# A change to a kernel

A Trainium2 kernel in Tile. Each change is traced through the code before it is run; then its result is given, and at the end why.

## The inputs

From the reference program:

~~~python
D_MODEL = 2048
BATCH = 1
SEQ = 256
DEPTH = 1
HEAD_DIM = 128
SB_HEADS = 8
DSA_HEADS = 8
IDX_HEADS = 16
IDX_DIM = 64
TOPK_MAX = 256
D_FF = 5632
CONV_WIDTH = 3
Q_BLOCK = 128
ROPE_THETA = 10000.0
NORM_EPS = 1e-6
N_MOD = 6
SB_WIDTH = SB_HEADS * HEAD_DIM
DSA_WIDTH = DSA_HEADS * HEAD_DIM
IDX_Q_WIDTH = IDX_HEADS * IDX_DIM
IN_SPLIT_SIZES = (SB_WIDTH, SB_WIDTH, SB_WIDTH, DSA_WIDTH, DSA_WIDTH, DSA_WIDTH,
                  IDX_Q_WIDTH, IDX_DIM, IDX_HEADS, D_MODEL, D_MODEL)
IN_WIDTH = 3 * SB_WIDTH + 3 * DSA_WIDTH + IDX_Q_WIDTH + IDX_DIM + IDX_HEADS + 2 * D_MODEL
CHUNK = 64
N_MIXERS = 4
CONV_KERNEL = 31
LN_EPS = 1e-5
RWKV_HEAD_DIM = 64
RWKV_HEADS = D_MODEL // RWKV_HEAD_DIM
DECAY_LORA = 96
AAA_LORA = 96
GATE_LORA = 256
GN_EPS = 64e-5
SHORT_KERNEL = 3
FOX_HEAD_DIM = 128
FOX_HEADS = D_MODEL // FOX_HEAD_DIM
D_FF_2 = 4 * D_MODEL
RMS_EPS = 1e-6
_drawn_inputs = setup_inputs
def setup_inputs(seed=0):
    out = dict(first_inputs(seed))
    for name, value in second_inputs(seed + 1).items():
        if name != "x":
            out[name + "_2"] = value
    return out
def setup_inputs(seed=0):
    import zlib
    import numpy as np
    out = dict(_drawn_inputs(seed))
    spreads = {}
    factors = {'g_mix': 2.698,
     'g_ffn': 3.582,
     'conv_b': 7.138,
     'norm1_g_2': 4.522,
     'norm2_g_2': 3.437,
     'cc_b_in_2': 4.357,
     'cc_ln_g_2': 4.228,
     'cc_ln_b_2': 4.84,
     'cc_b_out_2': 2.899,
     'final_g_2': 8.16,
     'cc_dw_b_2': 6.233}
    for name, (base, spread) in spreads.items():
        noise = np.random.default_rng([zlib.crc32(name.encode()), seed]).standard_normal(out[name].shape)
        drawn = base * np.exp(spread * noise) if base else spread * noise
        out[name] = jnp.asarray(drawn.astype(out[name].dtype))
    for name, factor in factors.items():
        out[name] = (out[name] * factor).astype(out[name].dtype)
    return out
~~~

## The kernel

This version passes the check below. Parts that the changes do not touch are left out, as marked.

~~~python
from collections import deque
from contextlib import ExitStack
import numpy as np
import concourse.bass as bass
import concourse.tile as tile
from concourse import mybir
from concourse._compat import with_exitstack
F32 = mybir.dt.float32
FR = mybir.dt.float32r
I32 = mybir.dt.int32
AF = mybir.ActivationFunctionType
OP = mybir.AluOpType
AX = mybir.AxisListType
P = 128
S = 256
D = 2048
KD = D // P
# ... lines 18 to 26 left out
NEG = -1.0e30
GONE = -3.0e38
EPS = 1e-6
LN_EPS = 1e-5
MAGIC = 12582912.0
_VEC = [
    ("b_ada", 6 * KD), ("g_mix", KD), ("g_ffn", KD), ("g_final", KD), ("norm1", KD), ("norm2", KD), ("final", KD),
# ... lines 34 to 44 left out
VOFF, NVEC = _offsets(_VEC)
VOFF2, NVEC2 = _offsets(_VEC2)
C_ID, C_TRI, C_ONE, C_SBM, C_DSM, C_INV = 0, 128, 256, 384, 768, 1152
# ... lines 48 to 52 left out
def _constants():
# ... lines 54 to 58 left out
    sb = np.where(i[:, None] >= i[None, :], NEG, 0.0)
    ds = np.where(i[None, :] > i[:, None], NEG, 0.0)
    for o, m in ((C_SBM, sb), (C_DSM, ds)):
# ... lines 62 to 69 left out
    c[:, C_INV + 3] = np.pi / 2
    c[:, C_INV + 4:C_INV + 6] = -0.5
    return c
# ... lines 73 to 79 stand in the diff
    nc = tc.nc
    R = 6
    LA = 2
    WORK = 8
    keep = ctx.enter_context(tc.tile_pool(name="keep", bufs=1))
    raw_p = ctx.enter_context(tc.tile_pool(name="raw", bufs=R))
    wp = ctx.enter_context(tc.tile_pool(name="wp", bufs=LA + 1))
# ... lines 87 to 89 left out
    pg = ctx.enter_context(tc.tile_pool(name="pg", bufs=4, space=bass.MemoryType.PSUM))
    pa = ctx.enter_context(tc.tile_pool(name="pa", bufs=3, space=bass.MemoryType.PSUM))
    vec = keep.tile([P, NVEC], F32, name="vec")
    con = keep.tile([P, NCON], F32, name="con")
    xres = keep.tile([P, KD, S], F32, name="xres")
    mod = keep.tile([P, 6 * KD], F32, name="mod")
    part = keep.tile([P, 2, 6 * KD], F32, name="part")
    aff = keep.tile([P, 5, KD], F32, name="aff")
    small = keep.tile([P, 16 + 2 * KD], F32, name="small")
    posn = keep.tile([P, S], F32, tag="k1", name="posn")
    trig = keep.tile([P, 4, S], F32, name="trig")
    ident = con[:, C_ID:C_ID + P]
    tri = con[:, C_TRI:C_TRI + P]
    ones = con[:, C_ONE:C_ONE + P]
    ones1 = con[:, C_ONE:C_ONE + 1]
    two = {}
    def vcol(name, j):
        if name in VOFF:
            o = VOFF[name] + j
            return vec[:, o:o + 1]
        o = VOFF2[name] + j
        return two["v"][:, o:o + 1]
    def second_vectors():
        v = keep.tile([P, 2048], F32, tag="multi", name="vec2")
        two["v"] = v
        two["pairs"] = [v[:, 1024 + i * 512:1536 + i * 512].rearrange("p (a s) -> p a s", a=2) for i in range(2)]
        two["n"] = 0
        nc.sync.dma_start(out=v[:, 0:NVEC2], in_=t["vec2"])
    def pair_tile():
        two["n"] ^= 1
        return two["pairs"][two["n"]]
    def slot(n, name):
        return sp.tile([P, 8, S], F32, tag=f"s{n}", name=name)
    def abank(name):
        return pa.tile([P, 512], F32, tag="a", name=name)
    def sbank(name):
        return pa.tile([P, 512], F32, tag="st", name=name, bufs=1)
    def tmp(name, cols=384):
        return tp.tile([P, 384], F32, tag="t", name=name, bufs=6)[:, :cols]
    def tmp2(name, cols=384):
        return tp.tile([P, 384], F32, tag="t2", name=name, bufs=5)[:, :cols]
    items = []
    epi = deque()
    bg = deque()
# ... lines 134 to 136 left out
    gseq = [0]
    def issue(u):
        name, k = u
        r = raw_p.tile([P, 1024], F32, tag="raw", name="raw")
        nc.sync.dma_start(out=r, in_=t[name][k])
        raws[u] = r
    def split_w(it):
        r = raws[it.uses]
        it.hi = wp.tile([P, 1024], FR, tag="hi", name="hi")
        it.lo = wp.tile([P, 1024], FR, tag="lo", name="lo")
        nc.scalar.activation(it.hi, r, AF.Copy)
        eng = nc.gpsimd if it.uses[0] == "cc_in" else nc.vector
        eng.tensor_tensor(it.lo, r, it.hi.bitcast(F32), op=OP.subtract)
    class Pairs:
        def __init__(self, n):
            self.t = [None] * n
        def new(self, p):
            self.t[p] = xp.tile([P, 2, 2, S], FR, tag="xs", name="xs")
            return self.t[p]
        def get(self, k, part):
            return self.t[k // 2][:, part, k % 2, :]
# ... lines 158 to 206 stand in the diff
                epi.append((seq, post))
        for gi in range(ng):
            it = Item((w, g * ng + gi), split_w, lambda it, k0=gi * kpg: mm(it, k0))
            if prep:
                it.prep = lambda k0=gi * kpg: prep(k0 // 2)
            if gi == 0:
                it.barrier, it.also = barrier, hook
# ... lines 214 to 219 stand in the diff
            r = raws[u]
            nc.vector.scalar_tensor_tensor(r, r, 1.0, two["c"][:, half * 1024:(half + 1) * 1024],
                                           op0=OP.mult, op1=OP.mult, accum_out=part[:, half, n:n + 1])
        return u, add
    def ada_sum(a, b):
        x, y = a * KD, b * KD
        nc.vector.tensor_tensor(mod[:, x:y], part[:, 0, x:y], part[:, 1, x:y], op=OP.add)
        nc.vector.tensor_tensor(mod[:, x:y], mod[:, x:y], vec[:, VOFF["b_ada"] + x:VOFF["b_ada"] + y], op=OP.add)
    def spread(cols, name):
        ps = abank(name)
        for tb in range(2):
            nc.tensor.matmul(ps[:, tb * P:(tb + 1) * P], cols[:, tb:tb + 1].to_broadcast([P, P]), ident,
                             start=True, stop=True)
        return ps[:, 0:S]
    mh = keep.tile([P, 2], F32, name="mh")
    def rstd(sums, eps, o):
        v = small[:, o:o + 2]
        nc.vector.tensor_scalar(v, sums, 1.0 / D, eps, op0=OP.mult, op1=OP.add)
        nc.gpsimd.tensor_tensor(v, v, mh, op=OP.pow)
        return v
    class Stat:
        EARLY = KD - 4
        def __init__(self, gain=None):
# ... lines 243 to 245 left out
            self.acc = [keep.tile([P, S], F32, name="sqacc", tag=("sq", "k0")[i]) for i in range(self.c)]
            if gain:
                self.rhs = small[:, 16:16 + 2 * KD].rearrange("p (k c) -> p k c", c=2)
                g = vec[:, VOFF[gain]:VOFF[gain] + KD]
                nc.gpsimd.memset(self.rhs[:, :, 0], 1.0)
                nc.gpsimd.tensor_tensor(self.rhs[:, :, 1], g, g, op=OP.mult)
        def add(self, x):
# ... lines 253 to 255 left out
            if j >= self.EARLY:
                s = tmp("sq", S)
                nc.scalar.activation(s, x, AF.Square)
                def late():
                    for tb in range(2):
                        nc.tensor.matmul(self.ps[:, tb * c:(tb + 1) * c], s[:, tb * P:(tb + 1) * P],
                                         ones1 if c == 1 else self.rhs[:, j], start=False, stop=(j == KD - 1),
                                         skip_group_check=True)
                later.append(late)
                return
            for i in range(c):
                sc = 1.0 if i == 0 else vcol(self.gain, j)
                if j == 0:
                    nc.scalar.activation(self.acc[i], x, AF.Square, scale=sc)
                else:
                    s = tmp("sq", S)
                    nc.scalar.activation(s, x, AF.Square, scale=sc)
# ... lines 273 to 275 left out
        def early(self):
            self.ps = sbank("sums")
            for i in range(self.c):
                for tb in range(2):
                    o = tb * self.c + i
                    nc.tensor.matmul(self.ps[:, o:o + 1], self.acc[i][:, tb * P:(tb + 1) * P], ones1,
                                     start=(i == 0 and tb == 0), stop=False, skip_group_check=True)
        def sums(self, i=0):
            return self.ps[:, 0:2 * self.c].rearrange("p (t c) -> p t c", c=self.c)[:, :, i]
    def rope(dst, ps, which, then=None):
        w = tmp("swp", S)
        nc.scalar.activation(w[0:64], ps[64:128], AF.Copy)
        nc.scalar.activation(w[64:128], ps[0:64], AF.Copy)
        nc.vector.tensor_tensor(dst, ps, trig[:, 2 * which], op=OP.mult)
        def rest():
            nc.vector.tensor_tensor(w, w, trig[:, 2 * which + 1], op=OP.mult)
            nc.vector.tensor_tensor(dst, dst, w, op=OP.add)
            if then:
# ... lines 294 to 316 stand in the diff
        for w in range(2):
            ang = trig[:, 2 * w]
            n, mm = trig[:, 2 * w + 1], posn
            nc.gpsimd.tensor_scalar(ang, posf, con[:, C_INV + w:C_INV + w + 1], None, op0=OP.mult)
            nc.gpsimd.tensor_scalar(n, ang, float(1.0 / _TWO_PI), MAGIC, op0=OP.mult, op1=OP.add)
            nc.gpsimd.tensor_scalar(n, n, MAGIC, None, op0=OP.subtract)
            for part in (PI1, PI2, PI3):
# ... lines 324 to 343 stand in the diff
        nc.scalar.activation(a, ang, AF.Abs)
        nc.scalar.activation(s, ang, AF.Sin)
        nc.scalar.activation(trig[:, 2 * w], a, AF.Sin, scale=-1.0, bias=con[:, C_INV + 3:C_INV + 4])
        nc.gpsimd.tensor_scalar(trig[:, 2 * w + 1], s, con[:, C_INV + 2:C_INV + 3], None, op0=OP.mult)
    stage = {}
    def piped(first, second, n):
        begun = set()
        def begin(p):
            if p < n and p not in begun:
                begun.add(p)
                first(p)
        def prep(p):
            begin(p)
            if p == 0:
                second(p)
            begin(p + 1)
            if p:
                second(p)
        return prep
    def h_prep(A, B, ready=None):
        xs = Pairs(KD // 2)
        us = {}
        def first(p):
            if ready:
                ready(p)
            d = xs.new(p)
            rb = stage["r1"]
            us[p] = [tmp("hn", S) for _ in range(2)]
            for i, u in enumerate(us[p]):
                k = 2 * p + i
                nc.vector.scalar_tensor_tensor(u, xres[:, k], A[:, k:k + 1], rb, op0=OP.mult, op1=OP.mult)
                nc.scalar.activation(d[:, 0, i], u, AF.Identity, bias=B[:, k:k + 1])
        def second(p):
            d = xs.t[p]
            for i, u in enumerate(us.pop(p)):
# ... lines 379 to 381 left out
        return xs, piped(first, second, KD // 2 if not ready else 0) if not ready else (lambda p: (first(p), second(p)))
    def g_prep(A):
        xs = Pairs(KD // 2)
        us = {}
        def first(p):
            d = xs.new(p)
            rb = stage["r1"]
            us[p] = u = pair_tile()
            for i in range(2):
                k = 2 * p + i
                nc.vector.scalar_tensor_tensor(u[:, i], xres[:, k], A(k), rb, op0=OP.mult, op1=OP.mult)
            nc.scalar.activation(d[:, 0], u, AF.Copy)
        def second(p):
            d = xs.t[p]
            nc.vector.tensor_tensor(d[:, 1], us.pop(p), d[:, 0].bitcast(F32), op=OP.subtract)
# ... lines 397 to 404 stand in the diff
        k = slice(2 * p, 2 * p + 2)
        q = [x.rearrange("p (a k) -> p a k", a=6)[:, 0:2, k] for x in (mod, part[:, 0], part[:, 1],
                                                                      vec[:, VOFF["b_ada"]:VOFF["b_ada"] + 6 * KD])]
        nc.vector.tensor_tensor(q[0], q[1], q[2], op=OP.add)
        nc.vector.tensor_tensor(q[0], q[0], q[3], op=OP.add)
        nc.vector.scalar_tensor_tensor(aff[:, 0, k], mod[:, KD + 2 * p:KD + 2 * p + 2], 1.0,
                                       vec[:, VOFF["g_mix"] + 2 * p:VOFF["g_mix"] + 2 * p + 2],
# ... lines 412 to 420 stand in the diff
        kr = tmp2("kr", S)
        kie = keep.tile([P, S], F32, tag="k0", name="kie")
        kio = keep.tile([P, S], F32, tag="k1", name="kio")
        wi = keep.tile([P, 2, NIH], F32, name="wi")
        m["kie"], m["kio"], m["wi"] = kie, kio, wi
        m["score"] = keep.tile([P, 384], F32, name="score")
        wit = tmp2("wit", S)
        nc.scalar.activation(wit[0:32], ps[32:64], AF.Copy)
        nc.gpsimd.memset(kie, 0.0)
        nc.gpsimd.memset(kio, 0.0)
        def weights():
            pt = abank("wi")
            for tb in range(2):
                nc.tensor.matmul(pt[:, tb * 32:(tb + 1) * 32], wit[0:32, tb * P:(tb + 1) * P],
                                 ident[0:32, 0:32], start=True, stop=True)
                nc.vector.tensor_scalar(wi[:, tb], pt[:, tb * 32:tb * 32 + NIH], NIH ** -0.5, None, op0=OP.mult)
            for o in (0, 64):
                nc.scalar.activation(kie[o:o + 32], kr[o:o + 32], AF.Copy)
                nc.scalar.activation(kio[o + 32:o + 64], kr[o:o + 32], AF.Copy)
            for h in range(NIH + 1):
                bg.append(lambda h=h: idx_head(h))
            bg.append(lambda: topk(0, 0, P, 0, 4))
            bg.append(lambda: topk(1, P, 384, 0, 4))
            bg.append(lambda: topk(0, 0, P, 4, 8))
            bg.append(lambda: topk(1, P, 384, 4, 8))
            bg.append(select)
        rope(kr, ps, 1, then=lambda: later.append(weights))
    def idx_head(h):
        if h > 0:
# ... lines 450 to 452 left out
            for tb, (x, y) in enumerate(((0, P), (P, 384))):
                nc.vector.scalar_tensor_tensor(sc[:, x:y], r[:, x:y], m["wi"][:, tb, h - 1:h], base[:, x:y],
# ... lines 455 to 458 left out
        q = m["qi"][:, h // 2]
        ps = abank("idx")
        nc.tensor.matmul(ps[:, 0:P], q[:, 0:P], ki[:, 0:P], start=True, stop=True)
        nc.tensor.matmul(ps[:, P:384], q[:, P:S], ki, start=True, stop=True)
        m["rl"] = r = tmp("rl")
        nc.scalar.activation(r, ps[:, 0:384], AF.Relu, scale=0.125)
    def topk(tb, a, b, r0, r1):
        sc = m["score"][:, a:b]
        for _ in range(r0, r1):
# ... lines 468 to 470 left out
    def select():
        sc = m["score"]
        u = tmp("sel")
        nc.vector.tensor_scalar(u, sc, GONE, 1.0, op0=OP.is_equal, op1=OP.subtract)
# ... lines 475 to 496 stand in the diff
            q, k = m["qb"][:, h], m["kb"][:, h]
            ps = abank("lg")
            nc.tensor.matmul(ps[:, 0:P], q[:, 0:P], k[:, 0:P], start=True, stop=True)
            nc.tensor.matmul(ps[:, P:384], q[:, P:S], k, start=True, stop=True)
            l = tmp2("l")
            nc.vector.scalar_tensor_tensor(l, ps[:, 0:384], SC, m["score"], op0=OP.mult, op1=OP.add)
            mx = tp.tile([P, 6], F32, tag="mx", name="mx", bufs=3)
            for b, (x, y) in enumerate(((0, P), (P, 384))):
                nc.vector.tensor_reduce(mx[:, b:b + 1], l[:, x:y], axis=AX.X, op=OP.max, negate=True)
                nc.scalar.activation(l[:, x:y], l[:, x:y], AF.Exp, bias=mx[:, b:b + 1],
                                     accum_out=mx[:, 2 + b:3 + b])
            nc.vector.reciprocal(mx[:, 4:6], mx[:, 2:4])
            for b, (x, y) in enumerate(((0, P), (P, 384))):
                nc.vector.tensor_scalar(l[:, x:y], l[:, x:y], mx[:, 4 + b:5 + b], None, op0=OP.mult)
            m["p", h] = l
        return f
    def dsa_b(h):
        def f():
            l = m.pop(("p", h))
            ps = abank("pt")
            for b in range(3):
                nc.tensor.transpose(ps[:, b * P:(b + 1) * P], l[:, b * P:(b + 1) * P], ident)
            w = tmp2("pT")
            nc.scalar.activation(w, ps[:, 0:384], AF.Copy)
            m["pT", h] = w
        return f
    def dsa_c(h):
        def f():
# ... lines 525 to 531 stand in the diff
            nc.tensor.matmul(ps[:, P:S], v[:, 0, c], w[:, P:2 * P], start=True, stop=False)
            nc.tensor.matmul(ps[:, P:S], v[:, 1, c], w[:, 2 * P:384], start=False, stop=True)
            nc.scalar.activation(m["yb"][:, h], ps[:, 0:S], AF.Copy)
        return f
    def sb_a(h):
        def f():
            if h == 0:
                nc.scalar.preload_act_table_set("natural_log_exp_and_others")
            q, k = m["qa"][:, h], m["ka"][:, h]
            ps = abank("z")
            nc.tensor.matmul(ps[:, 0:S], k[:, 0:P], q, start=True, stop=True)
            nc.tensor.matmul(ps[:, S:384], k[:, P:S], q[:, P:S], start=True, stop=True)
            z = tmp2("z")
            nc.vector.scalar_tensor_tensor(z, ps[:, 0:384], SC, con[:, C_SBM:C_SBM + 384],
                                           op0=OP.mult, op1=OP.add)
            e = tmp("e")
            nc.scalar.activation(e, z, AF.Abs)
            nc.scalar.activation(e, e, AF.Exp, scale=-1.0)
            nc.scalar.activation(e, e, AF.Ln, bias=1.0)
            s = tmp2("sp")
            nc.vector.scalar_tensor_tensor(s, z, 0.0, e, op0=OP.max, op1=OP.add)
            m["z", h] = z, s
        return f
    def sb_b(h):
        def f():
            z, s = m.pop(("z", h))
            ps = abank("suf")
            nc.tensor.matmul(ps[:, 0:384], tri, s, start=True, stop=False)
            nc.tensor.matmul(ps[:, P:S], ones, s[:, S:384], start=False, stop=True)
            nc.vector.tensor_tensor(z, z, ps[:, 0:384], op=OP.subtract)
            nc.scalar.activation(z, z, AF.Exp)
            m["w", h] = z
        return f
    def sb_c(h):
        def f():
# ... lines 567 to 573 stand in the diff
            nc.tensor.matmul(ps[:, P:S], v[:, 1, c], w[:, S:384], start=False, stop=True)
            nc.scalar.activation(m["ya"][:, h], ps[:, 0:S], AF.Copy)
        return f
    def need(name):
        while name not in m:
            bg.popleft()()
    def chain(a, b, c, name):
        for i in range(H + 2):
            if i < H:
                bg.append(a(i))
            if 0 <= i - 1 < H:
                bg.append(b(i - 1))
            if 0 <= i - 2 < H:
                bg.append(c(i - 2))
        bg.append(lambda: m.setdefault(name, True))
# ... lines 589 to 595 stand in the diff
    def sigmoid(name, i):
        def f():
            g = m[f"{name}{i // 2}"][:, 4 * (i % 2):4 * (i % 2) + 4]
            nc.scalar.activation(g, g, AF.Sigmoid)
        return f
    def merge_a(j):
# ... lines 602 to 608 stand in the diff
        def f(outs):
            d = m[f"mg{j // 8}"][:, j % 8]
            u = tmp("mb", S)
            nc.vector.tensor_tensor(u, outs[j % 4], m[f"gb{j // 8}"][:, j % 8], op=OP.mult)
            later.append(lambda: nc.vector.tensor_tensor(d, d, u, op=OP.add))
        return f
    def y_prep(xs, name):
        def prep(p):
            split_x(xs.new(p), m[name][:, 2 * p:2 * p + 2])
        return prep
    def res_epi(j, gain):
        def f(outs):
            nc.vector.scalar_tensor_tensor(xres[:, j], outs[j % 4], gain(j), xres[:, j],
                                           op0=OP.mult, op1=OP.add)
            later.append(lambda st=stage["stats"]: st.add(xres[:, j]))
        return f
    def drain_bg():
        while bg:
            bg.popleft()()
    def new_stats(gain=None):
        stage["stats"] = Stat(gain)
    def fill_ada(first):
        left = deque((n, h) for n in range(2 * KD, 6 * KD) for h in range(2))
        total = len(left)
        span = len(items) - first - 36
        for i in range(first + 2, len(items)):
            while left and (total - len(left)) * span < (i - first - 2) * total:
                items[i].extra.append(ada(*left.popleft()))
# ... lines 637 to 672 stand in the diff
                 [gate_epi(f"{gn}{j // 8}", gslots[gn, j // 8], j) for j in range(4 * i, 4 * i + 4)])
    xs_a, xs_b = Pairs(4), Pairs(4)
    for i in range(4):
        js = range(4 * i, 4 * i + 4)
        at = len(items)
        gemm("w_a", i, H, xs_a, [merge_a(j) for j in js], prep=y_prep(xs_a, "ya") if i == 0 else None,
             barrier=drain_bg if i == 0 else None)
        gemm("w_b", i, H, xs_b, [merge_b(j) for j in js], prep=y_prep(xs_b, "yb") if i == 0 else None)
        items[at + 1].also = sigmoid("ga", i)
        items[at + 3].also = sigmoid("gb", i)
# ... lines 683 to 689 left out
    for i in range(4):
        gemm("w_o", i, KD, xs_o, [res_epi(j, lambda j: aff[:, 1, j:j + 1]) for j in range(4 * i, 4 * i + 4)],
             prep=o_prep if i == 0 else None, hook=o_start if i == 0 else None)
    fill_ada(n0)
    def norm2():
        second_vectors()
        ada_sum(3, 6)
        v = rstd(stage["stats"].sums(), EPS, 0)
        stage["r1"] = spread(v, "rb")
        nc.vector.scalar_tensor_tensor(aff[:, 2], mod[:, 4 * KD:5 * KD], 1.0,
                                       vec[:, VOFF["g_ffn"]:VOFF["g_ffn"] + KD], op0=OP.add, op1=OP.mult)
        nc.vector.tensor_scalar(aff[:, 3], mod[:, 5 * KD:6 * KD], 1.0, None, op0=OP.add)
        m["f"] = [slot(n, "f") for n in (1, 2, 3, 5, 0, 4)]
    def conv3(ps, j, then):
        u = tmp2("cv", S)
        w = [vcol("conv_w", i * 2 * KF + j) for i in range(3)]
        nc.scalar.activation(u, ps, AF.Identity, scale=w[2], bias=vcol("conv_b", j))
# ... lines 707 to 713 left out
    def up_a(g, i):
        def f(outs):
            j = 2 * g + i
            def act():
                s = m["si", j] = tmp("si", S)
                nc.scalar.activation(s, a, AF.Silu)
            a = conv3(outs[i], j, act)
        return f
    def up_b(g, i):
        def f(outs):
            j = 2 * g + i
            b = conv3(outs[2 + i], KF + j, lambda: nc.vector.tensor_tensor(
                m["f"][j // 8][:, j % 8], m.pop(("si", j)), b, op=OP.mult))
        return f
    xs_u, prep_u = h_prep(aff[:, 2], mod[:, 3 * KD:4 * KD])
    for g in range(KF // 2):
        gemm("w_up", g, KD, xs_u, [up_a(g, 0), up_b(g, 0), up_a(g, 1), up_b(g, 1)],
             prep=prep_u if g == 0 else None, barrier=norm2 if g == 0 else None)
    for i in range(4):
# ... lines 733 to 735 left out
        gemm("w_down", i, KF, xs_d, [res_epi(j, lambda j: aff[:, 3, j:j + 1]) for j in range(4 * i, 4 * i + 4)],
             prep=d_prep, hook=(lambda: new_stats("g_final")) if i == 0 else None)
    def norm3():
        st = stage["stats"]
# ... lines 740 to 778 left out
        def f(outs):
            j = 2 * g + i
            s = tmp("sg", S)
            nc.scalar.activation(s, outs[2 + i], AF.Sigmoid, bias=vcol("b_in", KD + j))
            u = tp.tile([P, PAD + S], F32, tag="gu", name="gu", bufs=5)
            nc.gpsimd.memset(u[:, 0:PAD], 0.0)
            m["gu", j] = u
            def rest():
                nc.vector.scalar_tensor_tensor(u[:, PAD:], outs[i], vcol("b_in", j), s, op0=OP.add, op1=OP.mult)
                if i == 1:
                    dconv(g)
            later.append(rest)
# ... lines 791 to 834 left out
    def tap(j, acc, q, bias, last, first=False, dst=None):
        u, w = m["gu", j], vcol("dw", q * KD + j)
        def f():
            a = acc()
            out = a if not last else (cu(j) if dst is None else dst())
            if bias:
                nc.vector.tensor_scalar(out, u[:, q:q + S], w, vcol("dw_b", j), op0=OP.mult, op1=OP.add)
            elif first:
                nc.vector.tensor_scalar(out, u[:, q:q + S], w, None, op0=OP.mult)
            else:
                nc.vector.scalar_tensor_tensor(out, u[:, q:q + S], w, a, op0=OP.mult, op1=OP.add)
# ... lines 846 to 848 left out
        for tb in range(2):
# ... lines 850 to 862 left out
    def middle():
        mu = small[:, 8:10]
        nc.vector.tensor_scalar(mu, m["ln"][:, 4:6], 1.0 / (HALF * P), None, op0=OP.mult)
        def go():
            sb = spread(mu, "mid")
# ... lines 868 to 885 left out
    for g in range(KD // 2):
        gemm("cc_in", g, KD, xs_c, [glu(g, 0), glu(g, 1)],
             prep=prep_c if g == 0 else None, barrier=norm3 if g == 0 else None)
# ... lines 889 to 912 left out
        nc.vector.tensor_tensor(u, u, wide(stage["r1"]), op=OP.mult)
# ... lines 914 to 918 left out
        def f(outs):
            nc.vector.scalar_tensor_tensor(xres[:, j], outs[j % 4], vcol("b_out", j), xres[:, j],
                                           op0=OP.add, op1=OP.add)
            later.append(lambda st=stage["stats"]: st.add(xres[:, j]))
        return f
    for i in range(4):
        gemm("cc_out", i, KD, xs_s, [out_epi(j) for j in range(4 * i, 4 * i + 4)],
             prep=s_prep if i == 0 else None, barrier=ln if i == 0 else None)
# ... lines 927 to 932 left out
        def f(outs):
            r = tmp("rr", S)
            nc.scalar.activation(r, outs[j % 4], AF.Relu)
            later.append(lambda: nc.vector.tensor_tensor(m["hid"][j // 8][:, j % 8], r, outs[j % 4], op=OP.mult))
        return f
    for g in range(KM // 4):
        gemm("w1", g, KD, xs_m, [sq_epi(j) for j in range(4 * g, 4 * g + 4)],
             prep=prep_m if g == 0 else None, barrier=norm4 if g == 0 else None)
    def last_epi(j):
        def f(outs):
            nc.vector.tensor_tensor(xres[:, j], outs[j % 4], xres[:, j], op=OP.add)
            later.append(lambda st=stage["stats"]: st.add(xres[:, j]))
        return f
    for i in range(4):
# ... lines 947 to 949 left out
        gemm("w2", i, KM, xs_w, [last_epi(j) for j in range(4 * i, 4 * i + 4)], prep=w_prep,
             hook=new_stats if i == 0 else None)
    uses, left = [], {}
    for it in items:
        for u in ([it.uses] if it.uses else []) + [u for u, _ in it.extra]:
# ... lines 955 to 958 left out
    order = {u: k for k, u in enumerate(uses)}
    flow = {"issued": R, "done": set()}
    def used(u):
        left[u] -= 1
        if left[u]:
            return
        raws.pop(u)
        flow["done"].add(order[u])
        while flow["issued"] < len(uses) and flow["issued"] - R in flow["done"]:
            issue(uses[flow["issued"]])
            flow["issued"] += 1
    def run_later():
        now = later[:]
        later.clear()
        for f in now:
            f()
    def flush():
        while epi or later:
            run_later()
            if epi:
                epi.popleft()[1]()
    with tc.manual_schedule():
        start()
        n = len(items)
        nsplit = nprep = 0
        for i, it in enumerate(items):
            if it.barrier:
                flush()
# ... lines 987 to 1003 stand in the diff
            if it.also:
                it.also()
            k = 0
            while epi and (k == 0 or len(epi) > 4):
                epi.popleft()[1]()
                k += 1
            if bg and (k == 0 or i % 2):
                bg.popleft()()
            for _ in range(min(len(work), WORK)):
# ... lines 1013 to 1018 stand in the diff
        for g in range(4):
            o = sp.tile([P, 4, S], F32, tag=f"s{g}", name="o")
            for i in range(4):
                j = 4 * g + i
                nc.vector.scalar_tensor_tensor(o[:, i], xres[:, j], vcol("final", j), rb, op0=OP.mult, op1=OP.mult)
# ... lines 1024 to 1034 left out
def _layout(inp):
    w_in = inp["w_in"][0]
    o = np.cumsum([0, 1024, 1024, 1024, 1024, 1024, 1024, 1024, 64, 16, 2048, 2048])
    q_a, k_a, v_a, q_b, k_b, v_b, qi, ki, wi, g_a, g_b = (w_in[:, o[i]:o[i + 1]] for i in range(11))
    qi = qi.reshape(D, 8, 2, 2, 32).transpose(0, 1, 3, 2, 4).reshape(D, 1024)
    a = {"w_in": _retile(np.concatenate([qi, q_b, k_b, v_b, q_a, k_a, v_a, g_a, g_b], axis=1))}
# ... lines 1041 to 1045 left out
    ada = inp["w_ada"][0].reshape(2, 1024, 6 * KD, P)
    a["w_ada"] = np.ascontiguousarray(ada.transpose(2, 0, 3, 1)).reshape(12 * KD, P, 1024)
# ... lines 1048 to 1090 left out
~~~

## The check

Each version is built for the chip and then run in the instruction-level simulator with its race detector on. The run must end, and the outputs must be finite and agree with the reference within bounds. A version can fail by a data race, a semaphore race, a deadlock, NaN or inf, wrong values, a read of memory that it has not written, or a refusal by the build. The simulator fills memory that was never written with NaN and refuses most reads of bytes that still belong to an earlier tile. Tile gives a tile its slot at its first write; tiles of one tag take their slots in the order in which the code first writes them, while other ready work may be reordered; a deadlock over slots is found when the kernel is built.

## Change 1, to the kernel above

~~~diff
--- before.py
+++ after.py
@@ -73,7 +73,7 @@
 class Item:
     def __init__(self, uses, split=None, mm=None):
         self.uses, self.split, self.mm = uses, split, mm
-        self.prep = self.post = self.barrier = self.also = None
+        self.prep = self.post = self.barrier = self.also = self.enter = None
         self.extra = []
 @with_exitstack
 def block_kernel(ctx: ExitStack, tc: tile.TileContext, t):
@@ -158,49 +158,49 @@
     def split_x(dst, src):
         nc.scalar.activation(dst[:, 0], src, AF.Copy)
         nc.vector.tensor_tensor(dst[:, 1], src, dst[:, 0].bitcast(F32), op=OP.subtract)
-    def gemm(w, g, nk, xs, epis, G=4, prep=None, tok=False, barrier=None, post=None, banks=None,
-             hook=None):
+    def products(it, ps, xs, k0, kpg, nk, G, tok):
+        todo = [(kk, i) for kk in range(kpg) for i in range(2 if tok else G)]
+        if k0 + kpg == nk:
+            todo.sort(key=lambda x: (x[1] if tok else x[1] // 2, x[0]))
+        for kk, i in todo:
+            k = k0 + kk
+            xh, xl = xs.get(k, 0), xs.get(k, 1)
+            c = kk * G * P
+            first, last = k == 0, k == nk - 1
+            if tok:
+                b = slice(i * P, (i + 1) * P)
+                wh, wl = it.hi[:, c:c + 512], it.lo[:, c:c + 512]
+                mms = ((xh[:, b], wh), (xh[:, b], wl), (xl[:, b], wh))
+                o = ps[i]
+            else:
+                o = ps[i // 2][:, (i % 2) * S:(i % 2 + 1) * S]
+                wh = it.hi[:, c + i * P:c + (i + 1) * P]
+                wl = it.lo[:, c + i * P:c + (i + 1) * P]
+                mms = ((wh, xh), (wh, xl), (wl, xh))
+                first = first and i % 2 == 0
+            for n, (l, r) in enumerate(mms):
+                nc.tensor.matmul(o, l, r, start=(first and n == 0), stop=(last and n == 2),
+                                 skip_group_check=True)
+    def outputs(ps, G, tok):
+        return ps if tok else [ps[i // 2][:, (i % 2) * S:(i % 2 + 1) * S] for i in range(G)]
+    def finish_epis(seq):
+        while epi and epi[0][0] <= seq:
+            epi.popleft()[1]()
+    def next_group():
+        gseq[0] += 1
+        return gseq[0]
+    def gemm(w, g, nk, xs, epis, G=4, prep=None, tok=False, barrier=None, post=None, hook=None):
         kpg = 1024 // (G * P)
         ng = nk // kpg
-        seq = gseq[0] = gseq[0] + 1
+        seq = next_group()
         st = {}
-        def alloc():
-            while epi and epi[0][0] <= seq - 2:
-                epi.popleft()[1]()
-            n = 2 if (tok or G > 2) else 1
-            st["ps"] = banks() if banks else [pg.tile([P, 512], F32, tag="g", name="g") for _ in range(n)]
         def mm(it, k0):
             if k0 == 0:
-                alloc()
-            ps = st["ps"]
-            todo = [(kk, i) for kk in range(kpg) for i in range(2 if tok else G)]
-            if k0 + kpg == nk:
-                todo.sort(key=lambda x: (x[1] if tok else x[1] // 2, x[0]))
-            for kk, i in todo:
-                k = k0 + kk
-                xh, xl = xs.get(k, 0), xs.get(k, 1)
-                c = kk * G * P
-                if tok:
-                    b = slice(i * P, (i + 1) * P)
-                    wh, wl = it.hi[:, c:c + 512], it.lo[:, c:c + 512]
-                    nc.tensor.matmul(ps[i], xh[:, b], wh, start=(k == 0), stop=False)
-                    nc.tensor.matmul(ps[i], xh[:, b], wl, start=False, stop=False)
-                    nc.tensor.matmul(ps[i], xl[:, b], wh, start=False, stop=(k == nk - 1))
-                else:
-                    o = ps[i // 2][:, (i % 2) * S:(i % 2 + 1) * S]
-                    wh = it.hi[:, c + i * P:c + (i + 1) * P]
-                    wl = it.lo[:, c + i * P:c + (i + 1) * P]
-                    nc.tensor.matmul(o, wh, xh, start=(k == 0 and i % 2 == 0), stop=False,
-                                     skip_group_check=True)
-                    nc.tensor.matmul(o, wh, xl, start=False, stop=False, skip_group_check=True)
-                    nc.tensor.matmul(o, wl, xh, start=False, stop=(k == nk - 1),
-                                     skip_group_check=True)
+                finish_epis(seq - 2)
+                st["ps"] = [pg.tile([P, 512], F32, tag="g", name="g") for _ in range(2 if (tok or G > 2) else 1)]
+            products(it, st["ps"], xs, k0, kpg, nk, G, tok)
         def done():
-            ps = st["ps"]
-            if tok:
-                outs = ps
-            else:
-                outs = [ps[i // 2][:, (i % 2) * S:(i % 2 + 1) * S] for i in range(G)]
+            outs = outputs(st["ps"], G, tok)
             for f in epis:
                 epi.append((seq, lambda f=f: f(outs)))
             if post:
@@ -214,6 +214,56 @@
             if gi == ng - 1:
                 it.post = done
             items.append(it)
+    def lead(w, sets, chunks, xs, prep, feed):
+        nk = KD
+        owner = [None] * 4
+        last_seq = {}
+        def banks(q):
+            if q < 2:
+                return [pg.tile([P, 512], F32, tag="g", name="g") for _ in range(2)]
+            return [abank("v"), abank("v") if q == 2 else sbank("v")]
+        def enter(gr, q, again):
+            def f():
+                finish_epis(owner[q] or 0)
+                gr["ps"] = banks(q)
+                if again:
+                    for b in range(2):
+                        nc.scalar.activation(gr["ps"][b], gr["hold"](b), AF.Copy)
+            return f
+        def leave(gr):
+            def f():
+                for b in range(2):
+                    nc.scalar.activation(gr["hold"](b), gr["ps"][b], AF.Copy)
+            return f
+        def done(gr, q):
+            def f():
+                owner[q] = gr["seq"]
+                outs = outputs(gr["ps"], 4, gr["tok"])
+                for e in gr["epis"]:
+                    epi.append((gr["seq"], lambda e=e: e(outs)))
+                if gr["post"]:
+                    epi.append((gr["seq"], gr["post"]))
+            return f
+        for ci, ch in enumerate(chunks):
+            final = ci == len(chunks) - 1
+            for si, grs in enumerate(sets):
+                order = [(p, q) for p in ch for q in range(4)]
+                if final and si:
+                    order.sort(key=lambda x: x[1])
+                for p, q in order:
+                    gr = grs[q]
+                    it = Item((w, gr["g"] * 8 + p), split_w,
+                              lambda it, gr=gr, p=p: products(it, gr["ps"], xs, 2 * p, 2, nk, 4, gr["tok"]))
+                    if p == ch[0]:
+                        it.enter = enter(gr, q, ci > 0)
+                    if p == ch[-1]:
+                        it.post = done(gr, q) if final else leave(gr)
+                        if final:
+                            gr["seq"] = next_group()
+                    if si == 0 and q == 0:
+                        feed[p] = len(items)
+                        it.prep = lambda p=p: prep(p)
+                    items.append(it)
     def ada(n, half):
         u = ("w_ada", 2 * n + half)
         def add():
@@ -294,23 +344,45 @@
                 then()
         later.append(rest)
     def start():
-        pos = tmp2("pos", S).bitcast(I32)
-        c = two["c"] = keep.tile([P, 2048], F32, tag="multi", name="crow")
         nc.gpsimd.memset(mh, -0.5)
+        row = slot(5, "c")[0:1].rearrange("p a s -> p (a s)")
         nc.sync.dma_start(out=con[:, C_ID:C_SBM], in_=t["con"][:, C_ID:C_SBM])
+        nc.sync.dma_start(out=row, in_=t["c"])
         for q in range(4):
             nc.sync.dma_start(out=xres[:, 4 * q:4 * q + 4], in_=t["x"][:, 4 * q:4 * q + 4])
-            if q < 2:
-                h = slice(q * 1024, (q + 1) * 1024)
-                nc.sync.dma_start(out=c[:, h], in_=t["c"][:, h].broadcast_to([P, 1024]))
-                nc.scalar.activation(c[:, h], c[:, h], AF.Silu)
+        nc.sync.dma_start(out=vec, in_=t["vec"])
         for u in uses[:R]:
             issue(u)
-        nc.sync.dma_start(out=vec, in_=t["vec"])
-        nc.sync.dma_start(out=pos, in_=t["pos"].broadcast_to([P, S]))
+        c = two["c"] = keep.tile([P, 2048], F32, tag="multi", name="crow")
+        for q in range(4):
+            h = slice(q * 512, (q + 1) * 512)
+            ps = pg.tile([P, 512], F32, tag="g", name="c")
+            nc.tensor.matmul(ps, ones[0:1], row[:, h], start=True, stop=True)
+            nc.scalar.activation(c[:, h], ps, AF.Silu)
+        first_stats()
+    def first_stats():
+        sq = [slot(n, "sq") for n in (4, 6)]
+        for q in range(4):
+            x = sq[q // 2]
+            nc.scalar.activation(x[:, 4 * (q % 2):4 * (q % 2) + 4], xres[:, 4 * q:4 * q + 4], AF.Square)
+            if q % 2:
+                nc.vector.tensor_tensor(x[:, 0:4], x[:, 0:4], x[:, 4:8], op=OP.add)
+        a = sq[0]
+        nc.vector.tensor_tensor(a[:, 0:4], a[:, 0:4], sq[1][:, 0:4], op=OP.add)
+        nc.vector.tensor_tensor(a[:, 0:2], a[:, 0:2], a[:, 2:4], op=OP.add)
+        ps = sbank("sums0")
+        for j in range(2):
+            for tb in range(2):
+                nc.tensor.matmul(ps[:, tb:tb + 1], a[:, j, tb * P:(tb + 1) * P], ones1,
+                                 start=(j == 0 and tb == 0), stop=(j == 1), skip_group_check=True)
+        v = rstd(ps[:, 0:2], EPS, 0)
+        stage["r1"] = keep.tile([P, S], F32, tag="sq", name="rb0")
+        nc.scalar.activation(stage["r1"], spread(v, "rb"), AF.Copy)
+    def more_constants():
         nc.sync.dma_start(out=con[:, C_SBM:], in_=t["con"][:, C_SBM:])
-        first_stats()
-        stage["pos"] = pos
+        stage["pos"] = tmp2("pos", S).bitcast(I32)
+        nc.sync.dma_start(out=stage["pos"], in_=t["pos"].broadcast_to([P, S]))
+        bg.append(angles)
     def angles():
         posf = tmp2("posf", S)
         nc.gpsimd.tensor_copy(posf, stage["pos"])
@@ -324,20 +396,6 @@
                 nc.gpsimd.tensor_scalar(mm, n, part, None, op0=OP.mult)
                 nc.gpsimd.tensor_tensor(ang, ang, mm, op=OP.subtract)
             nc.gpsimd.tensor_scalar(ang, ang, 3.1415925, -3.1415925, op0=OP.min, op1=OP.max)
-    def first_stats():
-        ps = sbank("sums0")
-        for j in range(KD):
-            s = tmp("sq", S)
-            nc.scalar.activation(s, xres[:, j], AF.Square)
-            for tb in range(2):
-                nc.tensor.matmul(ps[:, tb:tb + 1], s[:, tb * P:(tb + 1) * P], ones1,
-                                 start=(j == 0 and tb == 0), stop=(j == KD - 1), skip_group_check=True)
-        stage["sums0"] = ps
-    def first_rstd():
-        v = rstd(stage["sums0"][:, 0:2], EPS, 0)
-        stage["r1"] = keep.tile([P, S], F32, tag="sq", name="rb0")
-        nc.scalar.activation(stage["r1"], spread(v, "rb"), AF.Copy)
-        angles()
     def tables(w):
         ang = trig[:, 2 * w]
         a, s = tmp("ta", S), tmp("ts", S)
@@ -397,8 +455,6 @@
         return xs, piped(first, second, KD // 2)
     m = {}
     def first_norm(p):
-        if p == 0:
-            first_rstd()
         if p == 4:
             bg.append(lambda: tables(1))
             bg.append(lambda: tables(0))
@@ -412,9 +468,7 @@
                                        op0=OP.add, op1=OP.mult)
     def qi_epi(j):
         def f(outs):
-            if "qi" not in m:
-                m["qi"] = slot(0, "qi")
-            rope(m["qi"][:, j], outs[j % 4], 1)
+            rope(place("qi", 0)[:, j], outs[j % 4], 1)
         return f
     def kw_epi(outs):
         ps = outs[0]
@@ -475,22 +529,30 @@
         nc.vector.scalar_tensor_tensor(sc, u, -NEG, con[:, C_DSM:C_DSM + 384], op0=OP.mult, op1=OP.add)
     def rope_epi(name, sl, j):
         def f(outs):
-            if name not in m:
-                m[name] = slot(sl, name)
-            rope(m[name][:, j], outs[j % 4], 0)
-        return f
+            rope(place(name, sl)[:, j], outs[j % 4], 0)
+        return f
+    def place(name, sl):
+        if name not in m:
+            m[name] = slot(sl, name)
+        return m[name]
     def copy_epi(name, sl, j):
         def f(outs):
-            if name not in m:
-                m[name] = slot(sl, name)
-            nc.scalar.activation(m[name][:, j], outs[j % 4], AF.Copy)
-        return f
+            nc.scalar.activation(place(name, sl)[:, j], outs[j % 4], AF.Copy)
+        return f
+    def tokens(name, sl):
+        if name not in m:
+            m[name] = slot(sl, name).rearrange("p a s -> p (a s)").rearrange("p (b c) -> p b c", b=2)
+        return m[name]
     def tok_epi(name, sl, g, tb):
         def f(outs):
-            if name not in m:
-                m[name] = slot(sl, name).rearrange("p a s -> p (a s)").rearrange("p (b c) -> p b c", b=2)
-            nc.scalar.activation(m[name][:, tb, g * 512:(g + 1) * 512], outs[tb], AF.Copy)
-        return f
+            nc.scalar.activation(tokens(name, sl)[:, tb, g * 512:(g + 1) * 512], outs[tb], AF.Copy)
+        return f
+    def tok_group(name, sl, g, i):
+        return {"g": g, "tok": True, "epis": [tok_epi(name, sl, i, tb) for tb in range(2)], "post": None,
+                "hold": lambda b: tokens(name, sl)[:, b, i * 512:(i + 1) * 512]}
+    def row_group(name, sl, g, i, epi, post=None):
+        return {"g": g, "tok": False, "epis": [epi(j) for j in range(4 * i, 4 * i + 4)], "post": post,
+                "hold": lambda b: place(name, sl)[:, 4 * i + 2 * b:4 * i + 2 * b + 2].rearrange("p a s -> p (a s)")}
     SC = 128 ** -0.5
     def dsa_a(h):
         def f():
@@ -525,7 +587,7 @@
             w = m.pop(("pT", h))
             v = m["vb"]
             if "yb" not in m:
-                m["yb"] = slot(4, "yb")
+                m["yb"] = slot(5, "yb")
             ps = abank("yb")
             c = slice(h * P, (h + 1) * P)
             nc.tensor.matmul(ps[:, 0:P], v[:, 0, c], w[:, 0:P], start=True, stop=True)
@@ -567,7 +629,7 @@
             w = m.pop(("w", h))
             v = m["va"]
             if "ya" not in m:
-                m["ya"] = slot(0, "ya")
+                m["ya"] = slot(4, "ya")
             ps = abank("ya")
             c = slice(h * P, (h + 1) * P)
             nc.tensor.matmul(ps[:, 0:S], v[:, 0, c], w[:, 0:S], start=True, stop=False)
@@ -589,7 +651,7 @@
     def gate_epi(name, sl, j):
         def f(outs):
             if name not in m:
-                need("sb" if name == "gb1" else "dsa")
+                need("sb" if name[1] == "a" else "dsa")
                 m[name] = slot(sl, name)
             nc.scalar.activation(m[name][:, j % 8], outs[j % 4], AF.Copy)
         return f
@@ -602,7 +664,7 @@
         def f(outs):
             n = f"mg{j // 8}"
             if n not in m:
-                m[n] = slot(6 + j // 8, n)
+                m[n] = slot((0, 3)[j // 8], n)
             nc.vector.tensor_tensor(m[n][:, j % 8], outs[j % 4], m[f"ga{j // 8}"][:, j % 8], op=OP.mult)
         return f
     def merge_b(j):
@@ -637,36 +699,35 @@
         assert not left
     W = "w_in"
     xs_h, prep_h = h_prep(aff[:, 0], mod[:, 0:KD], ready=first_norm)
-    gemm(W, 0, KD, xs_h, [qi_epi(j) for j in range(4)], prep=prep_h)
-    gemm(W, 1, KD, xs_h, [qi_epi(j) for j in range(4, 8)])
-    for i in range(2):
-        gemm(W, 6 + i, KD, xs_h, [tok_epi("vb", 3, i, tb) for tb in range(2)], tok=True,
-             banks=(lambda: [abank("v"), abank("v")]) if i == 0 else (lambda: [abank("v"), sbank("v")]))
-    lead = items[:]
-    items.clear()
+    def sb_start():
+        chain(sb_a, sb_b, sb_c, "sb")
+    sets = [
+        [tok_group("vb", 3, 6 + i, i) for i in range(2)] + [tok_group("va", 7, 12 + i, i) for i in range(2)],
+        [row_group("qi", 0, i, i, qi_epi) for i in range(2)]
+        + [row_group("qa", 5, 8 + i, i, lambda j: copy_epi("qa", 5, j)) for i in range(2)],
+        [row_group("qb", 1, 2 + i, i, lambda j: rope_epi("qb", 1, j)) for i in range(2)]
+        + [row_group("ka", 6, 10 + i, i, lambda j: copy_epi("ka", 6, j), sb_start if i else None) for i in range(2)],
+    ]
+    chunks = [[0], [1, 2], [3, 4], [5, 6, 7]]
     it = Item(None)
     it.extra = [ada(n, h) for n in (KD, 0, KD + 1, 1) for h in range(2)]
     items.append(it)
-    for p in range(KD // 2):
-        for g in range(4):
-            it = lead[8 * g + p]
-            if p + 1 < KD // 2:
-                n = 2 * p + 2 + g // 2 + KD * (1 - g % 2)
-                it.extra = [ada(n, 0), ada(n, 1)]
-            items.append(it)
-    n0 = len(items)
+    feed = {}
+    lead(W, sets, chunks, xs_h, prep_h, feed)
+    items[4].also = more_constants
+    a = 1
+    for ch in chunks[1:]:
+        us = [(n, h) for p in ch for n in (KD + 2 * p, 2 * p, KD + 2 * p + 1, 2 * p + 1) for h in range(2)]
+        b = feed[ch[-1]] + 1
+        for k, u in enumerate(us):
+            items[a + k * (b - a) // len(us)].extra.append(ada(*u))
+        a = b
+    n0 = a
     gemm("w_kw", 0, KD, xs_h, [kw_epi], G=1)
-    for name, g, sl in (("qb", 2, 1), ("kb", 4, 2)):
-        for i in range(2):
-            gemm(W, g + i, KD, xs_h, [rope_epi(name, sl, j) for j in range(4 * i, 4 * i + 4)],
-                 post=(lambda: chain(dsa_a, dsa_b, dsa_c, "dsa")) if (name, i) == ("kb", 1) else None)
-    for name, g, sl in (("qa", 8, 5), ("ka", 10, 6)):
-        for i in range(2):
-            gemm(W, g + i, KD, xs_h, [copy_epi(name, sl, j) for j in range(4 * i, 4 * i + 4)])
     for i in range(2):
-        gemm(W, 12 + i, KD, xs_h, [tok_epi("va", 7, i, tb) for tb in range(2)], tok=True,
-             post=(lambda: chain(sb_a, sb_b, sb_c, "sb")) if i else None)
-    gslots = {("ga", 0): 1, ("ga", 1): 2, ("gb", 0): 3, ("gb", 1): 5}
+        gemm(W, 4 + i, KD, xs_h, [rope_epi("kb", 2, j) for j in range(4 * i, 4 * i + 4)],
+             post=(lambda: chain(dsa_a, dsa_b, dsa_c, "dsa")) if i else None)
+    gslots = {("ga", 0): 6, ("ga", 1): 7, ("gb", 0): 1, ("gb", 1): 2}
     for gn, g in (("ga", 14), ("gb", 18)):
         for i in range(4):
             gemm(W, g + i, KD, xs_h,
@@ -987,17 +1048,24 @@
                 it.barrier()
             while nsplit < n and nsplit <= i + LA:
                 x = items[nsplit]
+                for u, f in x.extra:
+                    f()
+                    used(u)
+                if nprep == nsplit and (nprep == i or not x.barrier):
+                    if x.prep:
+                        x.prep()
+                    nprep += 1
                 if x.split:
                     x.split(x)
                     used(x.uses)
-                for u, f in x.extra:
-                    f()
-                    used(u)
                 nsplit += 1
-            while nprep < n and nprep <= i + LA and (nprep == i or not items[nprep].barrier):
+            while nprep < nsplit and (nprep == i or not items[nprep].barrier):
                 if items[nprep].prep:
                     items[nprep].prep()
                 nprep += 1
+            if it.enter:
+                it.enter()
+                it.enter = None
             if it.mm:
                 it.mm(it)
             run_later()
@@ -1013,6 +1081,10 @@
                 work.popleft()()
             if it.post:
                 it.post()
+            for x in items[i + 1:i + 3]:
+                if x.enter:
+                    x.enter()
+                    x.enter = None
         flush()
         v = rstd(stage["stats"].sums(), EPS, 0)
         rb = spread(v, "rb")
~~~

### Trace

1. Hunks in order.
- `Item` gains `enter`.
- `gemm` is cut into `products`, `outputs`, `finish_epis` and `next_group`; `banks=` goes.
- `lead` is new. It runs twelve groups in chunks of k, on PSUM tags `g` (4 banks), `a` (3) and `st` (1), with partial sums parked in SBUF slots.
- `start` broadcasts `c` by matmul from slot 5. `first_stats` squares into slots 4 and 6. `more_constants` is new and `first_rstd` goes.
- The epilogues use `place` and `tokens`; `tok_group` and `row_group` add `hold`.
- Slots move: yb 5, ya 4, mg 0 and 3, gates 6, 7, 1, 2.
- The sb chain starts before the kw and dsa work.
- The main loop runs `extra`, then `prep`, then `split`, and calls `enter` early.

2. `start`. `row` is partition 0 of slot 5, viewed as 1x2048 and filled by DMA. `matmul(ps, ones[0:1], row[:, h])` has K=1, M=128, N=512: one full bank, four times, on the four `g` tiles. `ones` lies in C_ID:C_SBM, loaded before it. Silu reads PSUM and writes `c`. Each read has a writer.

3. `first_stats`. Each slot receives eight squared column blocks, folded 8 to 4, then 4+4, then 4 to 2. The matmuls over j=0,1 finish the sum. `start` appears only at j=0, tb=0. Column 1 then meets a clear bit and overwrites, and j=1 adds. `mh` is set on the first line of `start`. `rstd` on GpSimd touches only SBUF. The values equal the old sum apart from rounding order.

4. Seeded accumulation is the sharpest question. `enter` with `again` writes `gr["hold"](b)` to PSUM by ScalarE, then `products` runs with `start=False`, since k>0. The Trainium skill's PSUM page says ScalarE writes leave the written bits alone, and that a matmul without first_mm adds only where the bit is set. Are all 512 columns set in every bank at chunk 1?
- `tok`: both banks get `start` at k=0 over 512 columns, so all are set.
- Rows: i=0 clears the bank and sets 0:256, then i=1 sets 256:512.
- `spread` in `first_stats` leaves one `a` bank set only at 128:256, and `sums0` leaves `st` with two columns. Chunk 0 afterwards rewrites all eight banks in full, three times.

Would a narrow writer reuse a bank during chunks 1 to 3? `angles`, `tables`, `first_norm`, `more_constants` and `rope` use no PSUM. `sb_a` and `weights` do, but they enter `bg` only after the last lead group. The c matmuls precede chunk 0. So bits are set wherever a seed is added.

5. Bank turnover. Chunk [1,2], set 0 is items 13 to 20. After item 19 (p=2, q=2) the window `items[i + 1:i + 3]` reaches set 1 q=0. Its previous owner's `leave` was emitted at item 17. In tag `a`, q2 takes two and q3 one, always in that order. In the final chunk, sets 1 and 2 are sorted by q. Entering q1 follows (q0, p=6) and calls `finish_epis(owner[1])`, so the old bank's readers come first. Sequence numbers 1 to 12 rise in item order. No write precedes the emptying of its bank.

6. Hold shapes. Rows: `4 * i + 2 * b` plus two blocks gives 512 columns, matching bank b with outputs 2b and 2b+1. Tokens: `[:, b, i*512:...]` matches ps[b]. The final epilogue overwrites the same tile after the hold was read, an order Tile tracks.

7. Raw ring. `order` lists `it.uses` before its extras, but the loop now consumes extras first. Item 1: use 8 is the weight, use 9 the ada row. After 0..7 are done, 14 are issued, so 9 is present. Using 9 issues nothing; using 8 then issues 14 and 15. With at most one extra per item after item 0, R=6 is ample.

8. Ada timing. feed[2]=17, so sixteen rows go on items 1 to 16. feed[4]=41 and the last row is on item 40. feed[7]=69 and the last is on item 68. Extras precede `prep`, so `part` is written before `first_norm` reads it. `fill_ada(70)` over 243 items has span 137 and empties.

9. Slots. yb in 5 follows qa, whose readers `sb_a` stand before dsa in the FIFO `bg`. ga in 6 and 7 follows ka and va, behind `need("sb")`. gb in 1 and 2 follows qb and kb, behind `need("dsa")`. mg in 0 and 3 comes after `drain_bg`. Lines 683 to 689 are left out.

10. Tag `t2` has five buffers. Could sb overlap kw? At item 99, `finish_epis(12)` runs `sb_start`, then `kw_epi` pops and takes kr and wit, then `sb_a(0)` takes z0 and s0. At item 100 `run_later` runs `rest`, which queues `weights`; `sb_a(1)` then takes z1 and wants a sixth, s1. s0 is freed only by the later `sb_b(0)`. kr and wit are freed by `weights` at item 101. Is there a cycle?
- kr's last readers are four ScalarE copies. They need the DVE `rest`, emitted before s1, and the memsets.
- ScalarE's instructions before them are the Abs, Exp and Ln of z1, and a split whose `hi` slot item 100's matmuls free. None needs s1.

So kr's slot comes free while VectorE waits for s1. The second `wi` matmul may wait on VectorE behind s1, but wit is not needed for s1. No cycle appears, unless the builder takes slots strictly in code order across all engines, which the printed lines do not show.

11. Later in sb: at `sb_a(2)`, z0, z1, s1, z2 and s2 make exactly five, with kr, wit and s0 gone. The idx work comes after sb and uses `t`.

12. Rope temporaries: during the final sets at most two epilogues pop between `run_later` calls, so six `t` buffers hold. Tables run from p=4, well before the qi ropes.

13. Weighing. No certain fault was met. The riskiest new access is the accumulation onto ScalarE seeds, closed by the full-width chunk 0 products with `first = k == 0`. The residual doubt is the slot wait of step 10, a possible build deadlock. The forecast is a pass.

Verdict before the run: it passes the check (chance of passing: 71 in 100).

### Result

The version passed the check.

## Why change 1 passed

A near version deadlocked:

~~~text
DeadlockException: Deadlock detected!
Tile z_3345 (needed by I-3346, InstMatmult from kernel.py::604) is waiting for a slot of tag 'a' of pool 'pa' (bufs=3); all of that tag's slots are held by v_3127, v_3128, v_3235.
Tile raw_3361 (needed by I-3362, InstDMACopy from kernel.py::141) is waiting for a slot of tag 'raw' (without tag= or offset=, a tile's tag is its name) of pool 'raw' (bufs=6); all of that tag's slots are held by raw_3244, raw_3246, raw_3278, raw_3280, raw_3312, raw_3314.
If the tiles on a line above must be live at the same time, raise bufs= for their tag or give some of them another tag.
  line 1159, in kernel: build(nc, {n: (a.shape, a.dtype) for n, a in arrays.items()})
[cut]
~~~

From that version to this one:

~~~diff
--- before.py
+++ after.py
@@ -706,6 +706,6 @@
         [row_group("qi", 0, i, i, qi_epi) for i in range(2)]
         + [row_group("qa", 5, 8 + i, i, lambda j: copy_epi("qa", 5, j)) for i in range(2)],
-        [row_group("ka", 6, 10 + i, i, lambda j: copy_epi("ka", 6, j), sb_start if i else None) for i in range(2)]
-        + [row_group("qb", 1, 2 + i, i, lambda j: rope_epi("qb", 1, j)) for i in range(2)],
+        [row_group("qb", 1, 2 + i, i, lambda j: rope_epi("qb", 1, j)) for i in range(2)]
+        + [row_group("ka", 6, 10 + i, i, lambda j: copy_epi("ka", 6, j), sb_start if i else None) for i in range(2)],
     ]
     chunks = [[0], [1, 2], [3, 4], [5, 6, 7]]
~~~

The easiest place to break was tag `a`, with three slots. In `lead`, q=2 takes two (`abank("v")` twice) and q=3 takes the third, and the final chunk of the last set runs q by q. `sb_a` also needs one for `z`.

The line that keeps it right puts the `ka` groups at q=2 and q=3, with `sb_start if i else None` on the last. `done` queues `post` behind all four epilogues of its group, so `sb_a(0)` is emitted at item 99, after every reader of the `v` tiles.

In the near version `ka` sat at q=0 and q=1. By the loop's counts `sb_start` then pops at item 94 and `sb_a(0)` at item 95. Three `qb` epilogues of q=2 are still queued and the q=3 products are unfinished. The message shows it: `z_3345` waits for tag `a`, held by `v_3127`, `v_3128`, `v_3235` (likely two of q=2, one of q=3). The products and copies that would free them stand behind `sb_a`'s instructions on the in-order engines. The `raw` line is likely a consequence.

The rule, that under `tc.manual_schedule()` a slot must not be awaited ahead of the instructions that release it on the same in-order engine, comes from the message and the code's order.

On a chip. No chip run of this version is shown, and a pass in the simulator leaves that open.

The trace in hindsight. The forecast was right. Step 4 held the deciding fact, that `sb_a` enters `bg` "only after the last lead group", but used it only for seeded accumulation; step 5 counted the `a` slots for `lead` alone. No step asked what an earlier `sb_start` would do to those slots.

Step 1 is false: "The sb chain starts before the kw and dsa work". The kw products are items 97 and 98, and `kw_epi` pops at item 99 just before `sb_a(0)`; only the dsa part holds.

Step 4 also errs on two points that leave its conclusion standing. `weights` does not enter `bg`: `rope(kr, ps, 1, then=lambda: later.append(weights))` puts it in `later`. `rope` does use PSUM: it reads its group's `ps`, though it writes none.

Recounted and right: feeds 17, 41, 69; last rows on 16, 40, 68; n0 70, 243 items, span 137; raw ring 14.

Step 10 left a guess about slot order; the result settles that no build deadlock arises. Step 9 names left-out lines.

To carry over. When a group of matmuls borrows a PSUM tag that background work also uses, check that the hook which queues that work is attached to the last group holding the tag, behind that group's epilogues.
